# A change to a kernel

A Trainium2 kernel in Tile for eight cores. Each change is traced through the code before it is run; then its result is given, and at the end why.

## The inputs

From the reference program:

~~~python
D_MODEL = 1024
BATCH = 1
SEQ = 1024
DEPTH = 1
D_CONV = D_MODEL // 2
CONV_WIDTH = 31
M_INNER = D_MODEL // 2
M_HEADS = 4
M_HEAD_DIM = M_INNER // M_HEADS
QK_CONV_WIDTH = 4
CHUNK = 64
N_GROUPS = 4
E_PER_GROUP = 8
N_EXPERTS = N_GROUPS * E_PER_GROUP
TOP_K = 2
D_EXPERT = D_MODEL // 2
EXPERT_ROWS = 128
RMS_EPS = 1e-6
LN_EPS = 1e-5
IN_WIDTHS = (D_CONV, D_CONV, M_INNER, M_INNER, M_INNER, M_INNER, M_HEADS, M_HEADS, D_MODEL, D_MODEL)
D_IN = 2 * D_CONV + 4 * M_INNER + 2 * M_HEADS + 2 * D_MODEL
kernel_name = "hybrid_conformer_mlstm_hmoe_adaln"
_drawn_inputs = setup_float32
def setup_float32(seed: int = 0) -> dict:
    key = jax.random.key(0)
    ks = jax.random.split(key, 32)
    L, D = DEPTH, D_MODEL
    def nrm(k, shape, scale):
        return jax.random.normal(k, shape, jnp.float32) * scale
    b_if = jnp.concatenate([
        nrm(ks[6], (L, M_HEADS), 0.1),
        jnp.linspace(3.0, 6.0, M_HEADS, dtype=jnp.float32)[None, :] + nrm(ks[7], (L, M_HEADS), 0.1)], axis=-1)
    return {
        "x": nrm(ks[0], (BATCH, SEQ, D), 1.0),
        "c": nrm(ks[1], (BATCH, D), 1.0),
        "w_ada": nrm(ks[2], (L, D, 6 * D), 0.5 * D ** -0.5),
        "b_ada": nrm(ks[3], (L, 6 * D), 0.02),
        "g_norm1": 1.0 + nrm(ks[4], (L, D), 0.02),
        "w_in": nrm(ks[5], (L, D, D_IN), D ** -0.5),
        "b_if": b_if,
        "conv_dw_w": nrm(ks[8], (L, CONV_WIDTH, D_CONV), CONV_WIDTH ** -0.5),
        "conv_dw_b": nrm(ks[9], (L, D_CONV), 0.02),
        "conv_ln_g": 1.0 + nrm(ks[10], (L, D_CONV), 0.02),
        "conv_ln_b": nrm(ks[11], (L, D_CONV), 0.02),
        "w_conv_out": nrm(ks[12], (L, D_CONV, D), D_CONV ** -0.5),
        "qk_conv_w": nrm(ks[13], (L, QK_CONV_WIDTH, 2 * M_INNER), QK_CONV_WIDTH ** -0.5),
        "qk_conv_b": nrm(ks[14], (L, 2 * M_INNER), 0.02),
        "m_norm_g": 1.0 + nrm(ks[15], (L, M_INNER), 0.02),
        "w_m_out": nrm(ks[16], (L, M_INNER, D), M_INNER ** -0.5),
        "w_out": nrm(ks[17], (L, D, D), D ** -0.5),
        "g_norm2": 1.0 + nrm(ks[18], (L, D), 0.02),
        "w_rg": nrm(ks[19], (L, D, N_GROUPS), D ** -0.5),
        "b_rg": nrm(ks[20], (L, N_GROUPS), 0.01),
        "w_re": nrm(ks[21], (L, D, N_EXPERTS), D ** -0.5),
        "b_re": nrm(ks[22], (L, N_EXPERTS), 0.01),
        "w_e_gate": nrm(ks[23], (L, N_EXPERTS, D, D_EXPERT), D ** -0.5),
        "w_e_up": nrm(ks[24], (L, N_EXPERTS, D, D_EXPERT), D ** -0.5),
        "w_e_down": nrm(ks[25], (L, N_EXPERTS, D_EXPERT, D), D_EXPERT ** -0.5),
        "g_final": 1.0 + nrm(ks[26], (D,), 0.02),
    }
def setup_float32(seed=0):
    import zlib
    import numpy as np
    out = dict(_drawn_inputs(seed))
    spreads = {}
    factors = {'b_ada': 2.913,
     'g_norm1': 8.0,
     'conv_dw_b': 8.0,
     'conv_ln_g': 8.0,
     'conv_ln_b': 8.0,
     'qk_conv_b': 8.0,
     'm_norm_g': 8.0,
     'g_norm2': 5.55,
     'b_rg': 8.0,
     'b_re': 8.0,
     'g_final': 2.8}
    for name, (base, spread) in spreads.items():
        noise = np.random.default_rng([zlib.crc32(name.encode()), seed]).standard_normal(out[name].shape)
        drawn = base * np.exp(spread * noise) if base else spread * noise
        out[name] = __import__('jax').numpy.asarray(drawn.astype(out[name].dtype))
    for name, factor in factors.items():
        out[name] = (out[name] * factor).astype(out[name].dtype)
    return out
def setup_inputs():
    return {k: jnp.asarray(v).astype(jnp.bfloat16) for k, v in setup_float32(0).items()}
~~~

## The kernel

This version passes the check below. Parts that the changes do not touch are left out, as marked.

~~~python
import numpy as np
import concourse.bass as bass
from concourse import mybir
from concourse.libnrt import get_dma_mask_from_physical, logical_to_physical_core_id, PhysicalAddress
RG = [list(range(8))]
NEG = -1.0e30
def input_shard_spec():
    return {}
def _const_table():
    t = np.zeros((128, 384), np.float32)
    p = np.arange(128)
    t[:, 0:128] = np.eye(128)
    t[:, 128:256] = (p[:, None] <= p[None, :])
    t[:, 256:384] = (p[:, None] < p[None, :])
    return t
def _core_table():
    t = np.zeros((8, 128, 784), np.float32)
    p = np.arange(128)
    for c in range(8):
        par, head = c & 1, c >> 1
        t[c, :, 0] = (1 - par) * 128.0 ** -0.5
        t[c, :, 1] = par * 128.0 ** -0.5
# ... lines 23 to 32 left out
def kernel(tc, ins, outs):
# ... lines 34 to 36 left out
    AF, OP, AX = mybir.ActivationFunctionType, mybir.AluOpType, mybir.AxisListType
    V, S, G, T = nc.vector, nc.scalar, nc.gpsimd, nc.tensor
# ... lines 39 to 44 left out
    def bcast(ap, n):
        return ap.unsqueeze(len(ap.shape)).to_broadcast(list(ap.shape) + [n])
    def exch(o, i, pat, kind, **kw):
        with tc.collective(replica_groups=RG, shared_outs=[o], sems=1) as cc:
            (r,) = cc.sems
            inc = cc.remote_dma_broadcast_einops(o, i, remote_sem=r, **{kind: pat}, **kw)
            return cc.wait_inc(r, inc, acquire=[o])
    with (
        tc.sbuf_pool(name="keep", bufs=1) as K,
        tc.psum_pool(name="ps", bufs=8) as PS,
        tc.tile_pool(name="dr", bufs=1, space=bass.MemoryType.DRAM) as DR,
    ):
        def ps(shape, dt, name):
            return PS.tile(shape, dt, name=name, tag="b")
        def warm(src, n, behind=None):
            pw_ = ps([128, 512], f32, "pw_")
            for _ in range(n):
                i = T.matmul(pw_[:], idb[:], src, start=True, stop=True)
                if behind is not None:
                    follow(i, behind)
        F_ = tc.sbuf_pool(name="pf", bufs=1, side="right")
        PF = F_.__enter__()
        A = tc.sbuf_pool(name="pa", bufs=1)
        PA = A.__enter__()
        X_ = tc.sbuf_pool(name="px", bufs=1)
        PX = X_.__enter__()
        pidg = nc.gpsimd.partition_id()
        headg = (pidg >> 1).with_bounds(min_val=0, max_val=3)
        rowsA = PA.tile([64, 128], bf, name="rowsA")
        rowsB = PA.tile([64, 128], bf, name="rowsB")
        V.memset(rowsB[:], 0.0)
        def ld(dst, src, eng=None):
            return (eng or nc.sync).dma_start(out=dst, in_=src)
        r128 = lambda ap: ap.rearrange("(k p) -> k p", p=128)
        ct = K.tile([128, 384], f32, name="ct")
        wsrc = ins["w_ada"][0].rearrange("(k p) c -> p k c", p=128)
        wada1 = PX.tile([128, 8, 256], bf, name="wada1")
# ... lines 82 to 84 left out
        wr = PX.tile([128, 8, 840], bf, name="wr")
        wada2 = PX.tile([128, 8, 512], bf, name="wada2")
        def ldw(o, n, c0, eng):
            return ld(wr[:, :, o:o + n], w_in[0][:, ds(c0, n)].rearrange("(k p) c -> p k c", p=128), eng)
        pts = K.tile([128, 12], f32, name="pts")
# ... lines 90 to 97 left out
        for j in range(8):
            xt = PX.tile([128, 1024], bf, name="xt", bufs=7)
# ... lines 100 to 114 left out
        ldw(128, 128, 1536 + head * 128, nc.sync)
        late = ld(wada2[:], wsrc[:, :, ds(pid * 512 + 2048, 512)])
        pt = PA.tile([128, 784], f32, name="pt")
        ld(pt[:, 12:784], ptab[:, :, 12:784][ds(pid, 1)].rearrange("o p f -> (o p) f"))
        dww = PA.tile([128, 64], bf, name="dww")
        V.memset(dww[:], 0.0)
        ld(dww[0:31, :], ins["conv_dw_w"][0][:, ds(pid * 64, 64)])
        bdw = PA.tile([128, 64], bf, name="bdw")
        V.memset(bdw[:], 0.0)
        ld(bdw[0:1, :], ins["conv_dw_b"][0].rearrange("(o c) -> o c", o=1)[:, ds(pid * 64, 64)])
        bif8 = PA.tile([128, 8], bf, name="bif8")
        ld(bif8[:], ins["b_if"][0:1, :].to_broadcast([128, 8]))
        brt = PA.tile([128, 36], bf, name="brt")
        ld(brt[:, 0:4], ins["b_rg"][0:1, :].to_broadcast([128, 4]))
        ld(brt[:, 4:36], ins["b_re"][0:1, :].to_broadcast([128, 32]))
        xo = K.tile([128, 1024], bf, name="xo")
        ld(xo[:], x[0][ds(pid * 128, 128), :])
        wrt_b = PA.tile([128, 8, 36], bf, name="wrt_b")
# ... lines 133 to 135 left out
        def load_expert(pool, e, offs=None):
            out, dmas = [], []
            for q, (nm, key, kt, n) in enumerate((("wg", "w_e_gate", 8, 512), ("wu", "w_e_up", 8, 512), ("wd", "w_e_down", 4, 1024))):
                kw = {} if offs is None else {"offset": offs + 8192 * q}
                t = pool.tile([128, kt, n], bf, name=f"{nm}{e}", **kw)
                src = ins[key][0][ds(pid + 8 * e, 1)].rearrange("o (k p) f -> p (o k) f", p=128)
                for h in range(2):
                    sl = slice(h * kt // 2, (h + 1) * kt // 2)
                    dmas.append((t[:, sl, :], src[:, sl, :]))
                out.append(t)
            wts.append(out)
            return dmas
        def fill(pieces, behind=None):
            ds_ = [ld(*p) for p in pieces]
            if behind is not None:
                after(ds_, behind)
        def after(insts, name):
            for q in insts:
                tc.add_manual_dep(q.ins, name.ins.name, mybir.DependencyInfo(mybir.DependencyClass.Sync, mybir.DependencyReason.DATA), reason="order of loads")
        def follow(i, o):
            tc.add_manual_dep(i.ins, o.ins.name, mybir.DependencyInfo(mybir.DependencyClass.NoSync, mybir.DependencyReason.DATA), reason="order on the engine")
        wout = PF.tile([128, 8, 1024], fr, name="wout", offset=0)
        wo_src = ins["w_out"][0].rearrange("(k p) c -> p k c", p=128)
        ybufs = [DR.tile([1024, 512], bf, name=f"ybuf{h}") for h in range(2)]
        zt = PA.tile([128, 256], bf, name="zt")
# ... lines 161 to 164 left out
        idb = K.tile([128, 128], bf, name="idb")
        V.tensor_copy(idb[:], idf)
        nhf = K.tile([128, 8], f32, name="nhf")
        V.memset(nhf[:], -0.5)
        def rsq(out, ms, n=1):
            return G.tensor_tensor(out, ms, nhf[:, 0:n], op=OP.pow)
        cols = K.tile([128, 128], f32, name="cols")
        prc = ps([128, 8], bf, "prc")
        T.transpose(prc[:], rowsA[0:8, :], idb[0:8, 0:8])
        cc8 = PA.tile([128, 8], f32, name="cc8")
        V.tensor_copy(cc8[:], prc[:])
        sc = PA.tile([128, 8], f32, name="sc")
        th = PA.tile([128, 8], f32, name="th")
# ... lines 178 to 180 left out
        cs = PA.tile([128, 8, 2], f16, name="cs")
        V.tensor_copy(cs[:, :, 0], sc[:])
        V.tensor_tensor(cs[:, :, 1], sc[:], cs[:, :, 0], op=OP.subtract)
        def matvec(w, n, name):
            pm = ps([128, n, 2], f32, "pm" + name)
            for m in range(n):
                for k in range(8):
                    T.matmul(pm[:, m, :], w[:, k, 128 * m:128 * m + 128], cs[:, k, :], start=k == 0, stop=k == 7)
            snd = K.tile([128, n], f32, name="ms" + name)
            mt = PA.tile([128, n, 2], f32, name="mt" + name)
            V.tensor_copy(mt[:], pm[:])
            snd_i = V.tensor_tensor(snd[:], mt[:, :, 0], mt[:, :, 1], op=OP.add)
            if name == "1":
                after(xld, snd_i)
            rcv = K.tile([128, 8, n], f32, name="mr" + name)
            return rcv, exch(rcv[:], snd[:], "R p f -> S p R f", "repeat")
        mr1, mwait = matvec(wada1, 2, "1")
        pr = ps([128, 64], bf, "pr")
        T.transpose(pr[:], rowsA[:], idb[0:64, 0:64])
        V.tensor_copy(cols[:, 0:64], pr[:])
        warm(wada1[:, 0:2, :], 10)
        ss = PA.tile([128, 8], f32, name="ss")
        rstd = PA.tile([128, 8], f32, name="rstd")
        junk = PX.tile([128, 1024], bf, name="junk")
        xT = PX.tile([128, 8, 1024], fr, name="xT")
        xord, sq0, vts = [], [], []
        def x_tile(j):
            px = ps([128, 8, 128], bf, "px")
            for k in range(8):
                T.transpose(px[:, k, :], xts[j][:, 128 * k:128 * k + 128], idb[:])
            i = (V.tensor_copy if j > 1 else S.copy)(xT[:, :, 128 * j:128 * j + 128], px[:])
            xord.append(i)
            if j > 1:
                follow(i, scaled)
            i = S.activation(junk[:], xts[j][:], AF.Square, accum_out=ss[:, j:j + 1])
            if j:
                follow(i, xord[1])
            else:
                sq0.append(i)
        def rstd_half(h, behind=None):
            c = slice(4 * h, 4 * h + 4)
            i = G.tensor_scalar(rstd[:, c], ss[:, c], 1.0 / 1024, 1e-6, op0=OP.mult, op1=OP.add)
            if behind is not None:
                follow(i, behind)
            tc.add_manual_dep(i.ins, mwait.ins.name, mybir.DependencyInfo(mybir.DependencyClass.NoSync, mybir.DependencyReason.DATA), reason="after the exchange")
            return rsq(rstd[:, c], rstd[:, c], 4)
        rbc = PX.tile([128, 1024], f32, name="rbc")
        def rbc_half(h):
            p1 = ps([128, 512], f32, "p1")
            for j4 in range(4):
                j = 4 * h + j4
                T.matmul(p1[:, 128 * j4:128 * j4 + 128], rstd[:, j:j + 1].to_broadcast([128, 128]), idf, start=True, stop=True)
            S.copy(rbc[:, 512 * h:512 * h + 512], p1[:])
        mod = K.tile([128, 48], f32, name="mod")
        V.tensor_tensor(mod[:, 0:16], mr1[:].rearrange("p r f -> p (r f)"), cols[:, 16:32], op=OP.add)
        a1 = K.tile([128, 8], f32, name="a1")
        V.scalar_tensor_tensor(a1[:], mod[:, 8:16], 1.0, cols[:, 8:16], op0=OP.add, op1=OP.mult)
        sh16 = K.tile([128, 8], f16, name="sh16")
        V.tensor_copy(sh16[:], mod[:, 0:8])
        wc = PX.tile([128, 8, 384], fr, name="wc")
        wt = PX.tile([128, 8, 452], fr, name="wt")
        for k in range(8):
            scaled = V.tensor_scalar(wt[:, k, 0:448], wr[:, k, 384:832], a1[:, k:k + 1], None, op0=OP.mult)
        ifm = PA.tile([128, 8, 2, 4], f32, name="ifm")
        V.tensor_tensor(ifm[:], wr[:, :, 832:840].rearrange("p k (a b) -> p k a b", a=2),
                        pts[:, 4:12].rearrange("p (a b) -> p a b", a=2).unsqueeze(1).to_broadcast([128, 8, 2, 4]), op=OP.mult)
        ifs = PA.tile([128, 8, 2], f32, name="ifs")
        V.tensor_reduce(ifs[:], ifm[:], axis=AX.X, op=OP.add)
        ifb = PA.tile([128, 8, 2], bf, name="ifb")
        V.tensor_copy(ifb[:], ifs[:])
        V.tensor_tensor(ifs[:], ifs[:], bcast(a1[:], 2), op=OP.mult)
        V.tensor_copy(wt[:, :, 448:450], ifs[:])
        V.tensor_tensor(wt[:, :, 450:452], ifs[:], wt[:, :, 448:450].bitcast(f32), op=OP.subtract)
        sht = PX.tile([128, 452], f32, name="sht")
        vt = PA.tile([128, 8, 130], fr, name="vt")
        cst = PA.tile([128, 2], f32, name="cst")
        V.memset(cst[:, 0:1], 1.0)
        V.memset(cst[:, 1:2], 0.0)
        V.tensor_copy(vt[:, :, 128:130], cst[:].unsqueeze(1).to_broadcast([128, 8, 2]))
        gsend = PA.tile([128, 8, 320], f16, name="gsend")
        ift = PA.tile([128, 8, 4], f32, name="ift")
        def setup_columns():
            prb = ps([128, 64], bf, "prb")
            T.transpose(prb[:], rowsB[:], idb[0:64, 0:64])
            V.tensor_copy(cols[:, 64:128], prb[:])
            psh = ps([128, 4], f32, "psh")
            for g in range(3):
                for k in range(8):
                    T.matmul(psh[:, g:g + 1], wr[:, k, 128 * g:128 * g + 128], sh16[:, k:k + 1], start=k == 0, stop=k == 7)
            shc = PA.tile([128, 4], f32, name="shc")
            V.tensor_copy(shc[:, 0:3], psh[:, 0:3])
            V.tensor_scalar(shc[:, 3:4], shc[:, 2:3], 0.5, None, op0=OP.mult)
            nsh = PA.tile([128, 2], f32, name="nsh")
            V.tensor_scalar(nsh[:], shc[:, 0:2], -1.0, None, op0=OP.mult)
            qkb = PA.tile([128, 2], f32, name="qkb")
            V.tensor_reduce(qkb[:], cols[:, 78:86].rearrange("p (g w) -> p g w", g=2), axis=AX.X, op=OP.add)
            V.tensor_tensor(qkb[:], qkb[:], shc[:, 0:2], op=OP.mult)
            V.tensor_tensor(qkb[:], qkb[:], cols[:, 76:78], op=OP.add)
            pw = ps([128, 32], f32, "pw")
            dw2 = PA.tile([32, 128], bf, name="dw2")
            i = V.tensor_copy(dw2[:].rearrange("p (d c) -> p d c", d=2), dww[0:32, :].unsqueeze(1).to_broadcast([32, 2, 64]))
            follow(i, xord[7])
            T.matmul(pw[:], dw2[:], idb[0:32, 0:32], start=True, stop=True)
            wl = PA.tile([128, 32], f32, name="wl")
            V.tensor_scalar(wl[:], pw[:], 0.5, None, op0=OP.mult)
            wp = PA.tile([128, 16], f32, name="wp")
            V.memset(wp[:], 0.0)
            V.tensor_copy(wp[0:64, :], wl[0:64, 0:32:2])
            V.tensor_copy(wp[64:128, 1:16], wl[64:128, 1:31:2])
            D = PA.tile([128, 16, 64], f16, name="D")
            G.tensor_tensor(D[0:64], idf[0:64, 0:64].unsqueeze(1).to_broadcast([64, 16, 64]), bcast(wp[0:64, :], 64), op=OP.mult)
            G.tensor_tensor(D[64:128], idf[64:128, 64:128].unsqueeze(1).to_broadcast([64, 16, 64]), bcast(wp[64:128, :], 64), op=OP.mult)
            dqs = []
            for g in range(2):
                dq = PA.tile([128, 4, 128], f16, name=f"dq{g}")
                G.tensor_tensor(dq[:], idf.unsqueeze(1).to_broadcast([128, 4, 128]), bcast(cols[:, 78 + 4 * g:82 + 4 * g], 128), op=OP.mult)
                dqs.append(dq)
            return dict(shc=shc, nsh=nsh, qkb=qkb, D=D, dqs=dqs)
        x_tile(0)
        x_tile(1)
        follow(sq0[0], xord[1])
        pt_ = ps([128, 450], f32, "pt_")
        for k in range(8):
            l = sh16[:, k:k + 1].to_broadcast([128, 128])
            T.matmul(pt_[:, 0:448], l, wr[:, k, 384:832], start=k == 0, stop=k == 7)
        for k in range(8):
            l = sh16[:, k:k + 1].to_broadcast([128, 128])
            T.matmul(pt_[:, 448:450], l, ifb[:, k, :], start=k == 0, stop=k == 7)
        V.tensor_copy(sht[:, 0:450], pt_[:])
        V.memset(sht[:, 450:452], 0.0)
        x_tile(2)
        for j in range(8):
            if j < 5:
                x_tile(j + 3)
            if j == 0:
                p0i = rstd_half(0)
            if j == 4:
                p1i = rstd_half(1, p0i)
                for k in range(8):
                    i = ld(wout[:, k, :], wo_src[:, k, :], nc.gpsimd)
                    after([i], late)
                    follow(i, p1i)
            if j >= 2 and j % 2 == 0:
                for k in range((j - 2) // 2 * 3, min(8, (j - 2) // 2 * 3 + 3)):
                    follow(S.activation(wc[:, k, :], wr[:, k, 0:384], AF.Copy, scale=a1[:, k:k + 1]), vts[j - 2])
            if j == 5:
                sc_ = setup_columns()
            if j >= 6:
                rbc_half(j - 6)
            pz = ps([128, 452], f32, "pzt")
            for k in range(8):
                T.matmul(pz[:], xT[:, k, 128 * j:128 * j + 128], wt[:, k, :], start=k == 0, stop=k == 7)
            zj = PX.tile([128, 448], f32, name="zj", bufs=2)
            V.scalar_tensor_tensor(zj[:], pz[:, 0:448], rstd[:, j:j + 1], sht[:, 0:448], op0=OP.mult, op1=OP.add)
            V.scalar_tensor_tensor(ift[:, j, :], pz[:, 448:452], rstd[:, j:j + 1], sht[:, 448:452], op0=OP.mult, op1=OP.add)
            S.activation(gsend[:, j, :], zj[:, 128:448], AF.Tanh, scale=0.5)
            vts.append(S.copy(vt[:, j, 0:128], zj[:, 0:128]))
        shc, nsh, qkb, D, dqs = (sc_[k] for k in ("shc", "nsh", "qkb", "D", "dqs"))
        U = PA.tile([128, 1064], f16, name="U")
        V.memset(U[:, 0:33], 0.0)
        for h in range(2):
            hs = slice(512 * h, 512 * h + 512)
            pz = ps([128, 512], f32, "pz")
            for k in range(8):
                T.matmul(pz[:], wc[:, k, 256:384], xT[:, k, hs], start=k == 0, stop=k == 7)
            tz = PX.tile([128, 512], f32, name="tz", bufs=2)
            V.tensor_tensor(tz[:], pz[:], rbc[:, hs], op=OP.mult)
            tb = PX.tile([64, 512], f32, name="tb", bufs=2)
            S.activation(tb[:], tz[64:128, :], AF.Tanh, scale=0.5, bias=shc[64:128, 3:4])
            V.tensor_scalar(tz[0:64, :], tz[0:64, :], shc[0:64, 2:3], None, op0=OP.add)
            V.scalar_tensor_tensor(U[0:64, 32 + 512 * h:544 + 512 * h], tb[:], 1.0, tz[0:64, :], op0=OP.add, op1=OP.mult)
            S.copy(U[64:128, 33 + 512 * h:545 + 512 * h], U[0:64, 32 + 512 * h:544 + 512 * h])
        qk = []
        for g in range(2):
            raw = PA.tile([128, 1032], f16, name=f"raw{g}")
            V.tensor_copy(raw[:, 0:8], nsh[:, g:g + 1].to_broadcast([128, 8]))
            qk.append(raw)
        def qk_half(g, h):
            pz = ps([128, 512], f32, "pz")
            for k in range(8):
                T.matmul(pz[:], wc[:, k, 128 * g:128 * g + 128], xT[:, k, 512 * h:512 * h + 512], start=k == 0, stop=k == 7)
            V.tensor_tensor(qk[g][:, 8 + 512 * h:520 + 512 * h], pz[:], rbc[:, 512 * h:512 * h + 512], op=OP.mult)
        bsel = PA.tile([128, 2, 4], f32, name="bsel")
        i = V.tensor_tensor(bsel[:], bif8[:].rearrange("p (a b) -> p a b", a=2), pts[:, 4:12].rearrange("p (a b) -> p a b", a=2), op=OP.mult)
        follow(i, xord[7])
        bia = PA.tile([128, 2], f32, name="bia")
        V.tensor_reduce(bia[:], bsel[:], axis=AX.X, op=OP.add)
        ig = PA.tile([128, 2, 8], f32, name="ig")
        V.tensor_tensor(ig[:].rearrange("p a j -> p j a"), ift[:, :, 0:2], ift[:, :, 2:4], op=OP.add)
        V.tensor_tensor(ig[:], ig[:], bcast(bia[:], 8), op=OP.add)
        ab = PA.tile([128, 8], f32, name="ab")
        V.scalar_tensor_tensor(ab[:], ig[:, 1, :], -1.0, ig[:, 1, :], op0=OP.mult, op1=OP.max)
        S.activation(ab[:], ab[:], AF.Exp, scale=-1.0)
        S.activation(ab[:], ab[:], AF.Ln, bias=1.0)
        lf = PA.tile([128, 8], f32, name="lf")
        V.scalar_tensor_tensor(lf[:], ig[:, 1, :], 0.0, ab[:], op0=OP.min, op1=OP.subtract)
        qk_half(0, 0)
        pF = ps([8, 256], f32, "pF")
        T.matmul(pF[:, 0:128], lf[:], tri, start=True, stop=True)
        T.matmul(pF[:, 128:256], ig[:, 0, :], idf, start=True, stop=True)
        Fs = PA.tile([8, 256], f32, name="Fs")
        V.tensor_copy(Fs[:], pF[:])
        qk_half(0, 1)
        po = ps([8, 1], f32, "po")
        T.matmul(po[:], stri[0:8, 0:8], Fs[:, 127:128], start=True, stop=True)
        off = PA.tile([8, 1], f32, name="off")
        V.tensor_copy(off[:], po[:])
        F = PA.tile([8, 128], f32, name="F")
        V.tensor_scalar(F[:], Fs[:, 0:128], off[:], None, op0=OP.add)
        gr = PA.tile([8, 128], f32, name="gr")
        V.tensor_tensor(gr[:], Fs[:, 128:256], F[:], op=OP.subtract)
        cm = PA.tile([8, 128], f32, name="cm")
        V.tensor_tensor_scan(cm[:], gr[:], gr[:], 0.0, op0=OP.max, op1=OP.max)
        onesb = PA.tile([128, 128], bf, name="onesb")
        V.memset(onesb[:], 1.0)
        csend = PA.tile([128, 8, 64], f32, name="csend")
        pcv = ps([128, 8, 64], f32, "pcv")
        for j in range(8):
            for m in range(16):
                o = 32 + 128 * j - 2 * m
                T.matmul(pcv[:, j, :], U[:, o:o + 128], D[:, 15 - m, :], start=m == 0, stop=False)
            T.matmul(pcv[:, j, :], onesb[:], bdw[:], start=False, stop=True)
            if j == 3:
                ptm = ps([8, 8], f32, "ptm")
                T.matmul(ptm[:], cm[:, 127:128].to_broadcast([8, 8]), idf[0:8, 0:8], start=True, stop=True)
                tm = PA.tile([8, 8], f32, name="tm")
                V.tensor_tensor(tm[:], ptm[:], tri[0:8, 0:8], op=OP.mult)
                tms = PA.tile([8, 8], f32, name="tms")
                sl = PA.tile([8, 8], f32, name="sl")
                V.tensor_scalar(sl[:], tri[0:8, 0:8], -1.0, 1.0, op0=OP.mult, op1=OP.add)
                V.tensor_tensor(tms[:], ptm[:], sl[:], op=OP.mult)
                pmx = PA.tile([8, 1], f32, name="pmx")
                V.tensor_reduce(pmx[:], tms[:], axis=AX.X, op=OP.max)
                nM = PA.tile([8, 128], f32, name="nM")
                V.tensor_scalar(nM[:], cm[:], pmx[:], -1.0, op0=OP.max, op1=OP.mult)
                nmt = PA.tile([8, 128], f32, name="nmt")
                V.tensor_tensor(nmt[:], nM[:], F[:], op=OP.subtract)
        pnm = ps([128, 512], f32, "pnm")
        for i in range(4):
            T.matmul(pnm[:, 128 * i:128 * i + 128], pt[0:8, 272 + 128 * i:400 + 128 * i], nM[:], start=True, stop=True)
        nmb = PA.tile([128, 512], f32, name="nmb")
        S.copy(nmb[:], pnm[:])
        pgc = ps([128, 16], f32, "pgc")
        T.matmul(pgc[:, 0:8], gr[:], idf[0:8, 0:8], start=True, stop=True)
        T.matmul(pgc[:, 8:12], nmt[:], pt[0:8, 268:272], start=True, stop=True)
        gc = PA.tile([128, 12], f32, name="gc")
        V.tensor_copy(gc[:], pgc[:, 0:12])
        S.copy(csend[:], pcv[:])
        qk_half(1, 0)
        qk_half(1, 1)
        flo = PA.tile([128, 4], f32, name="flo")
        S.activation(flo[:], gc[:, 8:12], AF.Exp)
        dgA = PA.tile([128, 2, 512], f32, name="dgA")
        for a in range(2):
            V.tensor_tensor(dgA[:, a, :].rearrange("p (i t) -> p i t", i=4), nmb[:].rearrange("p (i t) -> p i t", i=4),
                            pt[:, 12 + 128 * a:140 + 128 * a].unsqueeze(1).to_broadcast([128, 4, 128]), op=OP.add)
        grcv = K.tile([128, 8, 320], f16, name="grcv")
        exch(grcv[:], gsend[:], "R p S f -> S p R f", "rearrange")
        def layer_stats(pool, src, n, out, name):
            st = pool.tile([128, 6], f32, name="bn" + name, bufs=2)
            V.bn_stats(st[:], src)
            V.bn_aggr(out, st[:])
        crcv = K.tile([128, 8, 64], f32, name="crcv")
        cwait = exch(crcv[:], csend[:], "R p S f -> S p R f", "rearrange")
        mv = PA.tile([128, 2], f32, name="mv")
        layer_stats(PA, crcv[:].rearrange("p r c -> p (r c)"), 512, mv[:], "c")
        rs = PA.tile([128, 1], f32, name="rs")
        V.tensor_scalar(rs[:], mv[:, 1:2], 1e-5, None, op0=OP.add)
        rsq(rs[:], rs[:])
        mr2, mwait2 = matvec(wada2, 4, "2")
        X_.__exit__(None, None, None)
        W_ = tc.sbuf_pool(name="pw", bufs=1, side="right", reuse_waits="tile")
        PW = W_.__enter__()
        Y_ = tc.sbuf_pool(name="py", bufs=1, reuse_waits="tile")
        PY = Y_.__enter__()
        wco = PW.tile([128, 4, 1024], bf, name="wco", offset=0)
        wcol = ld(wco[:], ins["w_conv_out"][0].rearrange("(k p) c -> p k c", p=128))
        wmo = PW.tile([128, 4, 1024], bf, name="wmo", offset=8192)
        wmol = ld(wmo[:], ins["w_m_out"][0].rearrange("(k p) c -> p k c", p=128))
        ex0 = load_expert(PW, 0, 16384)
        after([wcol], cwait)
        after([wmol], mwait2)
        fill(ex0[0:2], mwait2)
        Es = []
        for s in range(8):
            i0 = s // 2
            n = 512 - 128 * i0
            E = PY.tile([128, n], f32, name=f"E{s}")
            S.activation(E[:, 0:128], dgA[:, s % 2, 128 * i0:128 * i0 + 128], AF.Exp, bias=gc[:, s:s + 1])
            if n > 128:
                S.activation(E[:, 128:n], nmb[:, 128 * i0 + 128:512], AF.Exp, bias=gc[:, s:s + 1])
            Es.append(E)
        qT = PA.tile([128, 512], f16, name="qT")
        kT = PA.tile([128, 1024], f16, name="kT")
        for g in range(2):
            dq = dqs[g]
            for h in range(2):
                pq = ps([128, 512], f32, "pq")
                for w in range(4):
                    T.matmul(pq[:], dq[:, w, :], qk[g][:, 5 + w + 512 * h:517 + w + 512 * h], start=w == 0, stop=w == 3)
                if g == 1:
                    S.activation(kT[:, 512 * h:512 * h + 512], pq[:], AF.Silu, bias=qkb[:, 1:2])
                else:
                    qs = PY.tile([128, 2, 2, 128], f32, name="qs", bufs=2)
                    S.activation(qs[:].rearrange("p a b c -> p (a b c)"), pq[:], AF.Silu, bias=qkb[:, 0:1])
                    q0 = PY.tile([128, 2, 128], f32, name="q0", bufs=2)
                    V.tensor_scalar(q0[:], qs[:, :, 0, :], pts[:, 0:1], None, op0=OP.mult)
                    V.scalar_tensor_tensor(qT[:, 256 * h:256 * h + 256].rearrange("p (a c) -> p a c", a=2),
                                           qs[:, :, 1, :], pts[:, 1:2], q0[:], op0=OP.mult, op1=OP.add)
        un = PY.tile([128, 512], f32, name="un")
        V.tensor_scalar(un[:], crcv[:].rearrange("p r c -> p (r c)"), mv[:, 0:1], rs[:], op0=OP.subtract, op1=OP.mult)
        P = [PY.tile([128, 512 - 128 * (q // 2)], fr, name=f"P{q}") for q in range(8)]
        for s in range(8):
            i0 = s // 2
            n = 512 - 128 * i0
            pS = ps([128, 512], f32, "pS")
            T.matmul(pS[:, 0:n], kT[:, 128 * s:128 * s + 128], qT[:, 128 * i0:512], start=True, stop=True)
            V.tensor_tensor(P[s][:], pS[:, 0:n], Es[s][:], op=OP.mult)
        pu = ps([128, 4, 128], f32, "pu")
        uT = PY.tile([128, 4, 128], f32, name="uT")
        uh = PY.tile([128, 2, 4, 128], bf, name="uh")
        for k in range(4):
            T.transpose(pu[:, k, :], un[:, 128 * k:128 * k + 128], idf)
        for k in range(4):
            S.activation(uT[:, k, :], pu[:, k, :], AF.Silu, scale=cols[:, 64 + k:65 + k], bias=cols[:, 68 + k:69 + k])
        S.copy(uh[:, 0], uT[:])
        G.tensor_tensor(uh[:, 1], uT[:], uh[:, 0], op=OP.subtract)
        hs_ = PY.tile([128, 8, 128], f32, name="hs_")
        pav = [ps([128, 2, 130], f32, "pav") for _ in range(2)]
        for i in range(4):
            for s in range(2 * i + 2):
                o = 128 * (i - s // 2)
                T.matmul(pav[i // 2][:, i % 2, :], P[s][:, o:o + 128], vt[:, s, :], start=s == 0, stop=s == 2 * i + 1)
        pyas = []
        for h in range(2):
            hs = slice(512 * h, 512 * h + 512)
            pya = ps([128, 512], f32, "pya")
            for k in range(8):
                T.matmul(pya[:], uh[:, k // 4, k % 4, :], wco[:, k % 4, hs], start=k == 0, stop=k == 7)
            pyas.append(pya)
        den = PY.tile([128, 4], f32, name="den")
        for a in range(2):
            V.tensor_copy(den[:, 2 * a:2 * a + 2], pav[a][:, :, 128])
        V.scalar_tensor_tensor(den[:], den[:], -1.0, den[:], op0=OP.mult, op1=OP.max)
        V.tensor_tensor(den[:], den[:], flo[:], op=OP.max)
        V.reciprocal(den[:], den[:])
        dpar = PY.tile([128, 2, 4], f32, name="dpar")
        for a in range(2):
            V.tensor_scalar(dpar[:, a, :], den[:], pts[:, 2 + a:3 + a], None, op0=OP.mult)
        for i in range(4):
            for a in range(2):
                if a:
                    S.activation(hs_[:, 2 * i + a, :], pav[i // 2][:, i % 2, 0:128], AF.Copy, scale=dpar[:, a, i:i + 1])
                else:
                    evac = V.tensor_scalar(hs_[:, 2 * i + a, :], pav[i // 2][:, i % 2, 0:128], dpar[:, a, i:i + 1], None, op0=OP.mult)
        hrcv = K.tile([128, 8, 128], f32, name="hrcv")
        hwait = exch(hrcv[:], hs_[:], "R p S f -> S p R f", "rearrange")
        i = V.tensor_tensor(mod[:, 16:48], mr2[:].rearrange("p r f -> p (r f)"), cols[:, 32:64], op=OP.add)
        follow(i, evac)
        bc = K.tile([128, 5, 8], f32, name="bc")
        V.tensor_scalar(bc[:, 0, :], mod[:, 16:24], 0.5, None, op0=OP.mult)
        V.scalar_tensor_tensor(bc[:, 1, :], mod[:, 32:40], 1.0, cols[:, 86:94], op0=OP.add, op1=OP.mult)
        V.tensor_copy(bc[:, 2, :], mod[:, 24:32])
        V.tensor_copy(bc[:, 3, :], mod[:, 40:48])
        V.tensor_copy(bc[:, 4, :], cols[:, 94:102])
        t1s = []
        for h in range(2):
            pya = pyas[h]
            t1 = PY.tile([128, 512], f32, name="t1", bufs=2)
            t1i = V.scalar_tensor_tensor(t1[:].rearrange("p (r c) -> p r c", r=2), grcv[:, 2 * h:2 * h + 2, 0:256], 1.0,
                                   pya[:].rearrange("p (r c) -> p r c", r=2), op0=OP.add, op1=OP.mult)
            t1s.append(t1)
            follow(t1i, evac)
        wrt = K.tile([128, 8, 36], f32, name="wrt")
        G.tensor_copy(wrt[:], wrt_b[:])
        psb = ps([128, 36], f32, "psb")
        for k in range(8):
            T.matmul(psb[:], bc[:, 2, k:k + 1].to_broadcast([128, 128]), wrt[:, k, :], start=k == 0, stop=k == 7)
        brf = K.tile([128, 36], f32, name="brf")
        bcf = bc[:].rearrange("p m k -> p (m k)")
        hml = K.tile([128, 3, 40], bf, name="hml")
        hmr = K.tile([128, 40], f32, name="hmr")
        V.tensor_copy(hml[:, 0], bcf)
        V.tensor_tensor(hmr[:], bcf, hml[:, 0], op=OP.subtract)
        V.tensor_copy(hml[:, 1], hmr[:])
        V.tensor_tensor(hmr[:], hmr[:], hml[:, 1], op=OP.subtract)
        V.tensor_copy(hml[:, 2], hmr[:])
        sel = K.tile([120, 40], bf, name="sel")
        V.tensor_tensor(sel[:], idb[0:120, 0:40], idb[0:120, 40:80], op=OP.add)
        V.tensor_tensor(sel[:], sel[:], idb[0:120, 80:120], op=OP.add)
        phm = ps([120, 128], bf, "phm")
        T.transpose(phm[:], hml[:].rearrange("p a c -> p (a c)"), idb[:])
        hmT = K.tile([120, 128], bf, name="hmT")
        S.copy(hmT[:], phm[:])
        def row_bc(dst, m, behind=None, last=None):
            for h in range(2):
                pb = ps([128, 512], f32, "pb")
                for k4 in range(4):
                    c = 8 * m + 4 * h + k4
                    i = T.matmul(pb[:, 128 * k4:128 * k4 + 128], sel[:, c:c + 1].to_broadcast([120, 128]), hmT[:], start=True, stop=True)
                    if behind is not None:
                        follow(i, behind)
                i = S.copy(dst[:, 512 * h:512 * h + 512], pb[:])
                if behind is not None:
                    follow(i, last)
        def row_mm(m, h):
            pb = ps([128, 512], f32, "pb")
            for k4 in range(4):
                c = 8 * m + 4 * h + k4
                T.matmul(pb[:, 128 * k4:128 * k4 + 128], sel[:, c:c + 1].to_broadcast([120, 128]), hmT[:], start=True, stop=True)
            return pb
        row1 = PW.tile([128, 1024], f32, name="row1", offset=65536)
        row_bc(row1[:], 0)
        warm(xo[:, 0:512], 9)
        hm = PY.tile([128, 4, 128], f32, name="hm")
        hv = hrcv[:].rearrange("p (h a) c -> p h a c", a=2)
        V.tensor_tensor(hm[:], hv[:, :, 0, :], hv[:, :, 1, :], op=OP.add)
        mh = PY.tile([128, 4, 2], f32, name="mh")
        for h in range(4):
            layer_stats(PY, hm[:, h, :], 128, mh[:, h, :], "h")
        rh = PY.tile([128, 4], f32, name="rh")
        hstat = V.tensor_scalar(rh[:], mh[:, :, 1], 1e-5, None, op0=OP.add)
        rsq(rh[:], rh[:], 4)
        follow(V.tensor_tensor(brf[:], psb[:], brt[:], op=OP.add), hstat)
        for h in range(4):
            V.tensor_scalar(hm[:, h, :], hm[:, h, :], mh[:, h, 0:1], rh[:, h:h + 1], op0=OP.subtract, op1=OP.mult)
        ho = PY.tile([128, 512], f32, name="un")
        hdone = V.scalar_tensor_tensor(ho[:].rearrange("p (r c) -> p r c", r=8), grcv[:, :, 256:320], 1.0,
                               hm[:].rearrange("p h c -> p (h c)").rearrange("p (r c) -> p r c", r=8), op0=OP.add, op1=OP.mult)
        ph = ps([128, 4, 128], f32, "ph")
        hT = PY.tile([128, 2, 4, 128], bf, name="hT")
        for k in range(4):
            T.transpose(ph[:, k, :], ho[:, 128 * k:128 * k + 128], idf)
        mg5 = PY.tile([128, 4], f32, name="mg5")
        V.tensor_scalar(mg5[:], cols[:, 72:76], 0.5, None, op0=OP.mult)
        V.tensor_tensor(hT[:, 0], ph[:], bcast(mg5[:], 128), op=OP.mult)
        for k in range(4):
            V.scalar_tensor_tensor(hT[:, 1, k, :], ph[:, k, :], mg5[:, k:k + 1], hT[:, 0, k, :], op0=OP.mult, op1=OP.subtract)
        mg = PY.tile([128, 1024], f32, name="hs_")
        for h in range(2):
            hs = slice(512 * h, 512 * h + 512)
            pyb = ps([128, 512], f32, "pyb")
            for k in range(8):
                T.matmul(pyb[:], hT[:, k // 4, k % 4, :], wmo[:, k % 4, hs], start=k == 0, stop=k == 7)
            t2 = PY.tile([128, 512], f32, name="t2", bufs=2)
            V.scalar_tensor_tensor(t2[:].rearrange("p (r c) -> p r c", r=2), grcv[:, 4 + 2 * h:6 + 2 * h, 0:256], 1.0,
                                   pyb[:].rearrange("p (r c) -> p r c", r=2), op0=OP.add, op1=OP.mult)
            (V if h else G).tensor_tensor(mg[:, hs], t1s[h][:], t2[:], op=OP.add)
        pmTs = []
        for h in range(2):
            pmT = ps([128, 4, 128], f32, "pmT")
            if h:
# ... lines 633 to 640 left out
        B_ = tc.sbuf_pool(name="pb", bufs=1, reuse_waits="tile")
        PB = B_.__enter__()
        fill(ex0[2:], hwait)
        fill(load_expert(PW, 1, 40960), hwait)
        W2_ = tc.sbuf_pool(name="pw2", bufs=1, side="right", reuse_waits="tile")
        PW2 = W2_.__enter__()
        ex2 = load_expert(PW2, 2)
        fill(ex2[:4], hwait)
        gtb = K2.tile([128, 2, 1024], f32, name="gtb")
        rw = K2.tile([128, 8, 4], f32, name="rw")
        iot = K2.tile([128, 640], f16, name="iot")
        G.iota(iot[:], pattern=[[1, 640]], base=0, channel_multiplier=0, allow_small_or_imprecise_dtypes=True)
        base = K2.tile([128, 4], f32, name="base")
        G.iota(base[:], pattern=[[128, 4]], base=1, channel_multiplier=0, allow_small_or_imprecise_dtypes=True)
        tw = K2.tile([128, 8, 9], bf, name="tw")
# ... lines 656 to 658 left out
        wrg = K2.tile([128, 8, 36], f32, name="wrg")
        G.tensor_tensor(wrg[:], wrt[:], bcast(bc[:, 1, :], 36), op=OP.mult)
        mT = PB.tile([128, 8, 128], fr, name="mT")
        for h in range(2):
            (V.tensor_copy if h else S.copy)(mT[:, 4 * h:4 * h + 4, :], pmTs[h][:])
        rows2 = PB.tile([128, 2, 1024], f32, name="rows2")
        for q in range(4):
            S.copy(rows2[:, q // 2, 512 * (q % 2):512 * (q % 2) + 512], pbs[q][:])
        x1 = K2.tile([128, 1024], f32, name="x1")
        s22 = PB.tile([128, 2], f32, name="s22")
        xr = PB.tile([128, 1024], f32, name="xr")
        for h in range(2):
            hs = slice(512 * h, 512 * h + 512)
            py = ps([128, 512], f32, "py")
# ... lines 673 to 676 left out
            jk = PB.tile([128, 512], bf, name="jk")
            sqi = S.activation(jk[:], x1[:, hs], AF.Square, accum_out=s22[:, h:h + 1])
        G.tensor_tensor(xr[:, 0:512], x1[:, 0:512], rows2[:, 0, 0:512], op=OP.mult)
        x1T = PB.tile([128, 8, 128], f32, name="x1T")
# ... lines 681 to 686 left out
        s2 = PB.tile([128, 1], f32, name="s2")
# ... lines 688 to 692 left out
        h2b = PB.tile([128, 1024], bf, name="h2b")
# ... lines 694 to 696 left out
        h2all = DR.tile([1024, 1024], bf, name="h2all")
# ... lines 698 to 700 left out
        lg = PB.tile([128, 36], f32, name="lg")
        V.scalar_tensor_tensor(lg[:], pl[:], s2[:], brf[:], op0=OP.mult, op1=OP.add)
        gm = PB.tile([128, 1], f32, name="gm")
        V.tensor_reduce(gm[:], lg[:, 0:4], axis=AX.X, op=OP.max)
        oh = PB.tile([128, 4], f32, name="oh")
        V.tensor_scalar(oh[:], lg[:, 0:4], gm[:], None, op0=OP.is_equal)
        tg = PB.tile([128, 4], f32, name="tg")
        V.tensor_scalar(tg[:], lg[:, 0:4], gm[:], None, op0=OP.subtract)
        S.activation(tg[:], tg[:], AF.Tanh, scale=0.5)
        tq = PB.tile([128, 4], f32, name="tq")
# ... lines 711 to 713 left out
        pg = PB.tile([128, 1], f32, name="pg")
        V.tensor_reduce(pg[:], tg[:], axis=AX.X, op=OP.add)
        V.reciprocal(pg[:], pg[:])
        pen = PB.tile([128, 4], f32, name="pen")
        V.tensor_scalar(pen[:], oh[:], -1.0, -NEG, op0=OP.add, op1=OP.mult)
        lm = PB.tile([128, 4, 8], f32, name="lm")
# ... lines 720 to 722 left out
        m8 = PB.tile([128, 8], f32, name="m8")
        V.max(m8[:], lmf)
        dd = PB.tile([128, 2], f32, name="dd")
# ... lines 726 to 730 left out
        e1 = PB.tile([128, 32], f32, name="e1")
        e2 = PB.tile([128, 32], f32, name="e2")
        V.tensor_scalar(e1[:], lmf, m8[:, 0:1], dd[:, 0:1], op0=OP.is_equal, op1=OP.mult)
        V.tensor_scalar(e2[:], lmf, m8[:, 1:2], dd[:, 1:2], op0=OP.is_equal, op1=OP.mult)
        rsend = PB.tile([128, 8, 4], f32, name="rsend")
# ... lines 736 to 743 left out
        ex3 = load_expert(PF, 3, 0)
        fill(ex3[:2])
        B_.__exit__(None, None, None)
        M_ = tc.sbuf_pool(name="pm", bufs=1, reuse_waits="tile")
        PC = M_.__enter__()
        ones_b = PC.tile([128, 128], bf, name="ones_b")
        V.memset(ones_b[:], 1.0)
        stri_b = PC.tile([128, 128], bf, name="stri_b")
        V.tensor_copy(stri_b[:], stri)
        ind = PC.tile([128, 8, 4], bf, name="ind")
# ... lines 754 to 760 left out
        wtok = PC.tile([128, 8], f32, name="wtok")
# ... lines 762 to 765 left out
        rks = PC.tile([128, 9, 4], f32, name="rks")
        V.tensor_copy(rks[:], prk[:])
        rk = rks[:, 0:8, :]
        t0 = PC.tile([128, 8, 4], f32, name="t0")
        t1_ = PC.tile([128, 8, 4], f32, name="t1_")
        isx = PC.tile([128, 8, 4], f32, name="isx")
        slot = PC.tile([128, 8], f32, name="slot")
        slx = PC.tile([128, 8], f32, name="slx")
# ... lines 774 to 779 left out
        oh = PC.tile([128, 8, 512], bf, name="oh")
        for j in range(8):
            V.tensor_scalar(oh[:, j, :], iot[:, 0:512], slot[:, j:j + 1], None, op0=OP.is_equal)
        def index(p_, n, iug, ius, wsl, name, tiles=None):
            sl, ix = tiles or (PC.tile([128, n, 9], f32, name="sl" + name), PC.tile([128, n], f32, name="ix" + name))
            V.tensor_copy(sl[:], p_)
            V.scalar_tensor_tensor(ix[:], sl[:, :, 0], 128.0, sl[:, :, 1], op0=OP.mult, op1=OP.add)
            V.tensor_copy(iug[:], ix[:])
            V.tensor_scalar(ix[:], ix[:], 2048.0, None, op0=OP.add)
            V.scalar_tensor_tensor(ix[:], sl[:, :, 4], -2048.0, ix[:], op0=OP.mult, op1=OP.add)
            V.tensor_copy(ius[:], ix[:])
            V.tensor_tensor(wsl[:], sl[:, :, 2], sl[:, :, 3], op=OP.add)
            return sl
        gathers = []
        def fetch(iug, c, name, bufs=1, xg=None):
            xg = xg or PC.tile([128, 1024], bf, name=name, bufs=bufs)
            gathers.append(G.indirect_dma_start(out=xg[:], out_offset=None, in_=h2all[:], in_offset=bass.IndirectOffsetOnAxis(ap=iug[:, c:c + 1], axis=0)))
            return xg
        def scatter(ys, h, ius, c):
            return G.indirect_dma_start(out=ybufs[h][:], out_offset=bass.IndirectOffsetOnAxis(ap=ius[:, c:c + 1], axis=0),
                                        in_=ys[:], in_offset=None, bounds_check=1023, oob_is_err=False)
        turned = []
        def turn(xg, name, eng, bufs=1, xT=None):
            pxg = ps([128, 8, 128], bf, "pxg")
            for k in range(8):
                i = T.transpose(pxg[:, k, :], xg[:, 128 * k:128 * k + 128], idb[:])
            turned.append(i)
            xT = xT or PC.tile([128, 8, 128], bf, name=name, bufs=bufs)
            eng(xT[:], pxg[:])
            return xT
        def gate_up(e, xT, mask, name, bufs=1):
# ... lines 811 to 817 left out
            sg = PC.tile([128, 512], f32, name="sg" + name, bufs=bufs)
            if mask is None:
                S.activation(sg[:], pg_[:], AF.Silu)
            hb = PC.tile([128, 512], bf, name="hb" + name, bufs=bufs)
# ... lines 822 to 828 left out
        def turn_h(hb, hT, eng):
            phb = ps([128, 4, 128], bf, "phb")
            for f in range(4):
                T.transpose(phb[:, f, :], hb[:, 128 * f:128 * f + 128], idb[:])
            eng(hT, phb[:])
        iug = PC.tile([128, 4], u32, name="iug")
        ius = PC.tile([128, 4], u32, name="ius")
        wsl = PC.tile([128, 4], f32, name="wsl")
# ... lines 837 to 843 left out
        ov = PC.tile([128, 5], f32, name="ov")
        V.memset(ov[:, 0:1], 0.0)
        V.tensor_scalar(ov[:, 1:5], rks[:, 8, :], -128.0, 0.0, op0=OP.add, op1=OP.max)
        cn = PC.tile([1, 4], f32, name="cn")
# ... lines 848 to 852 left out
        cni = PC.tile([1, 1], i32, name="cni")
        V.scalar_tensor_tensor(cni[:], ov[0:1, 4:5], 16.0, cn[:, 0:1], op0=OP.mult, op1=OP.add)
        ovb = PC.tile([128, 4], f32, name="ovb")
# ... lines 856 to 860 left out
        ohxs = [PC.tile([128, 8, 128], bf, name=f"ohx{q}") for q in range(2)]
        xt_ = (PC.tile([128, 1], u32, name="ugx"), PC.tile([128, 1], u32, name="usx"), PC.tile([128, 1], f32, name="wsx"))
        slb = (PC.tile([128, 1, 9], f32, name="slx_"), PC.tile([128, 1], f32, name="ixx"))
        xgx = PC.tile([128, 1024], bf, name="xgx")
        xTx = PC.tile([128, 8, 128], bf, name="xTx")
        ya = PC.tile([128, 1024], f32, name="ya")
        follow(V.memset(ya[:], 0.0), slxi)
        def xindex(sx, ohx, behind=None):
            for j in range(8):
                V.tensor_scalar(ohx[:, j, :], iot[:, 0:128], sx[:, j:j + 1], None, op0=OP.is_equal)
            pix = ps([128, 1, 9], f32, "pi")
            for j in range(8):
                i = T.matmul(pix[:, 0, :], ohx[:, j, :], tw[:, j, :], start=j == 0, stop=j == 7)
                if behind is not None:
                    follow(i, behind)
            sl = index(pix[:], 1, *xt_, "x", slb)
            return xt_, sl, fetch(xt_[0], 0, None, xg=xgx)
        scat = [[], []]
        def apart(i, h):
            for o in scat[h]:
                tc.declare_no_dep(i.ins, o.ins, reason="the blocks of a core hold disjoint tokens")
            scat[h].append(i)
        def xpass(t, sl, e):
            hb = gate_up(e, xTx, sl[:, 0, 5 + e:6 + e], "x")
            hT = PC.tile([128, 4, 128], bf, name="hTx")
            turn_h(hb, hT[:], V.tensor_copy)
            for h in range(2):
                hs = slice(512 * h, 512 * h + 512)
                pd = ps([128, 512], f32, "pd")
                for f in range(4):
                    T.matmul(pd[:], hT[:, f, :], wts[e][2][:, f, hs], start=f == 0, stop=f == 3)
                V.scalar_tensor_tensor(ya[:, hs], pd[:], t[2][:], ya[:, hs], op0=OP.mult, op1=OP.add)
        def xout(t):
            for h in range(2):
                ys = PC.tile([128, 512], bf, name="ysx", bufs=2)
                V.tensor_tensor(ys[:], ya[:, 512 * h:512 * h + 512], gtb[:, 0, 512 * h:512 * h + 512], op=OP.mult)
                i = scatter(ys, h, t[1], 0)
                apart(i, h)
        word = nc.values_load(cni[0:1, 0:1], min_val=0, max_val=16399)
        with tc.If((word >> 4) > 128):
            slx2 = PC.tile([128, 8], f32, name="slx2")
# ... lines 902 to 911 left out
        t, sl, xg = first = xindex(slx, ohxs[0], turned[-1])
        fill(ex2[4:] + ex3[2:], gathers[-1])
        hall = PC.tile([128, 4, 4, 128], bf, name="oh")
        hbs = []
# ... lines 916 to 931 left out
        yrs = [PW.tile([128, 8, 512], bf, name=f"yr{h}", offset=8192 * h) for h in range(2)]
        with tc.collective(replica_groups=RG, shared_outs=[yrs[0][:], yrs[1][:]], sems=2) as cc:
            incs = []
            for h in range(2):
                hs = slice(512 * h, 512 * h + 512)
                for e in range(4):
                    ys = PC.tile([128, 512], bf, name="ys", bufs=4)
# ... lines 939 to 948 left out
        D_ = tc.sbuf_pool(name="pd", bufs=1, reuse_waits="tile")
        PC = D_.__enter__()
        x2 = PC.tile([128, 1024], f32, name="x2")
        x2g = PC.tile([128, 1024], f32, name="x2g")
        s33 = PC.tile([128, 2], f32, name="s33")
        for h in range(2):
# ... lines 955 to 965 left out
            jk2 = PC.tile([128, 512], bf, name="jk2")
            S.activation(jk2[:], x2[:, hs], AF.Square, scale=1.0 / 32, accum_out=s33[:, h:h + 1])
            half0 = V.tensor_tensor(x2g[:, hs], x2[:, hs], gtb[:, 1, hs], op=OP.mult)
        s3 = PC.tile([128, 1], f32, name="s3")
# ... lines 970 to 972 left out
        ob = [PC.tile([128, c.stop - c.start], bf, name=f"ob{i}") for i, c in enumerate(cuts)]
# ... lines 974 to 998 left out
~~~

## The check

Each version is built for the chip and then run in the instruction-level simulator with its race detector on. The run must end, and the outputs must be finite and agree with the reference within bounds. A version can fail by a data race, a semaphore race, a deadlock, NaN or inf, wrong values, a read of memory that it has not written, or a refusal by the build. The simulator fills memory that was never written with NaN and refuses most reads of bytes that still belong to an earlier tile. Tile gives a tile its slot at its first write; tiles of one tag take their slots in the order in which the code first writes them, while other ready work may be reordered; a deadlock over slots is found when the kernel is built.

## Change 1, to the kernel above

~~~diff
--- before.py
+++ after.py
@@ -325,6 +325,7 @@
                     follow(S.activation(wc[:, k, :], wr[:, k, 0:384], AF.Copy, scale=a1[:, k:k + 1]), vts[j - 2])
             if j == 5:
                 sc_ = setup_columns()
+                mr2, _ = matvec(wada2, 4, "2")
             if j >= 6:
                 rbc_half(j - 6)
             pz = ps([128, 452], f32, "pzt")
@@ -447,7 +448,6 @@
         rs = PA.tile([128, 1], f32, name="rs")
         V.tensor_scalar(rs[:], mv[:, 1:2], 1e-5, None, op0=OP.add)
         rsq(rs[:], rs[:])
-        mr2, mwait2 = matvec(wada2, 4, "2")
         X_.__exit__(None, None, None)
         W_ = tc.sbuf_pool(name="pw", bufs=1, side="right", reuse_waits="tile")
         PW = W_.__enter__()
@@ -459,8 +459,8 @@
         wmol = ld(wmo[:], ins["w_m_out"][0].rearrange("(k p) c -> p k c", p=128))
         ex0 = load_expert(PW, 0, 16384)
         after([wcol], cwait)
-        after([wmol], mwait2)
-        fill(ex0[0:2], mwait2)
+        after([wmol], cwait)
+        fill(ex0[0:2], cwait)
         Es = []
         for s in range(8):
             i0 = s // 2
~~~

### Trace

1. Hunks in order.
 - Hunk 1 adds `mr2, _ = matvec(wada2, 4, "2")` at `j == 5`, after `setup_columns()`. It touches one PSUM tile of tag "b" (`pm2`), PA `mt2`, K `ms2` and `mr2`, one collective with one semaphore, and reads `wada2` and `cs`.
 - Hunk 2 removes the same call from after `rsq(rs[:], rs[:])`, before `X_.__exit__`.
 - Hunk 3 makes the loads of `wmo` and of `ex0[0:2]` wait on `cwait` in place of `mwait2`.

2. Are the inputs written before the earlier read? `wada2` is filled by `late = ld(wada2[:], ...)`, traced long before the loop, and `cs` is written by the two V instructions before `mr1`. Both are Tile tiles, so the matmuls wait for the DMA and the copies. `late` sits on the sync queue; some lines near it are left out, but any order given to it there could name only instructions traced before the loop, so it cannot wait on anything from `j == 5` onward.

3. Operands and accumulation. `pm` is [128, 4, 2] fp32, 32 bytes per partition, in one bank. Trip m=0 writes `pm[:, 0, :]` for k=0..7 with `start` at k=0; m=1 starts a new group in the same bank. The Trainium skill states that a first matmul clears written bits over the whole bank but leaves data. Group m=0 is already finished at k=7, and m=3 ends likewise, so no open group loses its bits. Groups in `pzt` or `psh` use other tiles, and each PSUM tile is padded to a bank.

4. Can slots of tag "b" lock up? At j=5 the first writes go `prb`, `psh`, `pw`, `pm2`, `pzt` (j=5), then `p1` at j=6. Readers: `prb` by a V copy, `psh` by `shc`, `pw` by `wl`, `pm2` by `mt`. Each reader is traced directly after its writer and depends only on earlier work. Of eight slots, none is held by a tile whose reader needs a later slot: `px` tiles up to j=7 were traced by trip 4, and their copies need only `scaled` or transposes. At the old place one slot fewer was requested here and one more later; the sequence remains acyclic.

5. Does the exchange block something it needs? `exch` sends `snd` and then waits. The wait's engine can be inferred from `rstd_half`, whose G instruction has a NoSync edge to `mwait`: Pool. Pool work ahead of it includes `p0i`, `p1i`, the `wout` loads (which need `late`), `D` and `dq`. The send needs `pm2`, `mt2` and `ms2`, all on PE and V. Do those need Pool results that might be queued behind the wait? `pm2` needs none; V work placed ahead of it, such as `zj`, needs `rstd`, from `rstd_half(0)` and, from j=4, `p1i`, both traced earlier. Every core runs the same program, so each sends before it waits. The cost is only a Pool pause.

6. Remote buffers and semaphores. `mr2` is a K tile with its own name and bufs=1, so no earlier tile's reader is outstanding when peers write. The collective takes its own semaphore through `cc.sems`, names `shared_outs=[o]`, and the reader goes through `acquire=[o]`. The order of collectives becomes mr1, mr2, grcv, crcv, hrcv, identical on each core. How semaphores are handed out is the builder's matter; the printed lines share none between exchanges.

7. Reads of `mr2`: only `mod[:, 16:48]`, after `hwait`'s lines, following `evac`. The acquired output orders that read without the name `mwait2`. Both printed uses of `mwait2` are replaced.

8. What did the removed waits protect? `wmo` and `wg0` occupy PW offsets 8192 and 16384, possibly over PX tiles such as `xT`, `wc` or `wada2`. PW is opened after `X_.__exit__` with `reuse_waits="tile"`, so a first write waits for the accessors of the tile formerly there. `mwait2` implied that `wada2` had been read; now those matmuls lie far earlier, and their release is tracked anyway. `wcol` already relied on just `cwait`, which comes before the old matvec. `qk_half(1, 1)` reads `xT` and `wc` without being implied by `cwait`, which again falls to the tile wait. `cwait` is defined before hunk 3.

9. Space and names: `mt2`, `ms2` and `mr2` are created once as before, in the same pools. `_` and the loop's `i` disturb nothing printed; `matvec` keeps its loop variables local, and `after(xld, snd_i)` fires only for "1".

10. Weighing: no fault was found. The riskiest access is the load of `wmo` and `wg0` over PX space with a weaker explicit wait, closed by `reuse_waits="tile"`; next is the Pool wait inside the loop, closed by the send's independence from later Pool work. The forecast is a pass, with left-out lines and collective internals as residual risk.

Verdict before the run: it passes the check (chance of passing: 86 in 100).

### Result

The version passed the check.

## Why change 1 passed

A near version deadlocked:

~~~text
concourse.bass_interp.DeadlockException: Deadlock detected!
Core 0, ins I-884, BassTilePoolBoundary (release boundary of pool px) from kernel.py::450 deadlocked waiting for instruction I-998, InstMatmult from kernel.py::188 to complete in instruction I-884
Core 0, ins I-884, BassTilePoolBoundary (release boundary of pool px) from kernel.py::450 deadlocked waiting for instruction I-999, InstMatmult from kernel.py::188 to complete in instruction I-884
Core 0, ins I-884, BassTilePoolBoundary (release boundary of pool px) from kernels/tile_own
~~~

From that version to this one:

~~~diff
--- before.py
+++ after.py
@@ -326,4 +326,5 @@
             if j == 5:
                 sc_ = setup_columns()
+                mr2, _ = matvec(wada2, 4, "2")
             if j >= 6:
                 rbc_half(j - 6)
@@ -496,5 +497,4 @@
             T.matmul(pS[:, 0:n], kT[:, 128 * s:128 * s + 128], qT[:, 128 * i0:512], start=True, stop=True)
             V.tensor_tensor(P[s][:], pS[:, 0:n], Es[s][:], op=OP.mult)
-        mr2, _ = matvec(wada2, 4, "2")
         pu = ps([128, 4, 128], f32, "pu")
         uT = PY.tile([128, 4, 128], f32, name="uT")
~~~

The move could most easily have broken at the release of pool px. `wada2` is a `PX.tile`, and `matvec` reads it in its `T.matmul(pm[:, m, :], w[:, k, ...], ...)` lines, so those matmuls must be issued before the boundary that `X_.__exit__(None, None, None)` sets. In this version the call stands at `if j == 5:`, far before the exit, so the boundary waits only on instructions ahead of it.

In the near version the call stood after the loop that computes `P[s]`, well after `X_.__exit__`. Its message shows the release boundary of px waiting for `InstMatmult` I-998 and I-999, numbered after the boundary I-884. They are the matvec matmuls on `wada2`: counted from the marks of the left-out lines, kernel.py::188 is the `T.matmul` line inside `matvec`, and the moved call is the only matvec call traced after the boundary. The boundary waits for matmuls traced later, and, since this deadlocks, something that they wait for presumably waits for the boundary; the message as printed does not show what.

The rule comes from the message and the code: an access to a pool's tile that is traced after the pool is exited makes the release boundary wait for it, which locks when that access in turn waits, directly or not, for something that waits for the boundary. The loads moved to `cwait` need no `mwait2`, because `reuse_waits="tile"` appears to order the reuse of the bytes (its behaviour is inferred from its name and the pass). `mod[:, 16:48]` is ordered by `acquire=[o]`.

On a chip. No chip run of this version is shown, and a pass in the simulator leaves that open.

The trace in hindsight. The forecast was right. Steps 2, 7 and 8 carry it: `wada2` is loaded earlier, the reader is ordered by the acquired buffer, and the bytes are guarded on reuse. Step 8 says "those matmuls lie far earlier, and their release is tracked anyway", but it does not name the trace order against `X_.__exit__`, which matters in the near version.

Step 5 is false: "The cost is only a Pool pause". `cc.wait_inc` is not run as a wait here and holds no engine; this core's later accesses to `mr2` wait for the count. Its inference that the wait sits on Pool falls with it. Step 10 repeats the error when it ranks "the Pool wait inside the loop" as a risk. Step 8's `reuse_waits="tile"` reading is a guess from the name. The pass settles the doubts over slots and the earlier exchange for the checker.

To carry over. When a call that reads a pool's tile is moved, check that it is still traced before that pool's `__exit__`, and that each wait it supplied to others has a replacement defined earlier.
